# A change to a kernel

A Trainium2 kernel in raw Bass. Each change is traced through the code before it is run; then its result is given, and at the end why.

## The inputs

From the reference program:

~~~python
D_MODEL = 1024
BATCH = 1
SEQ = 1024
DEPTH = 2
PLE_DIM = 256
N_HEADS_DIFF = 4
DIFF_HEAD_DIM = 128
DIFF_HALF = DIFF_HEAD_DIM // 2
N_HEADS_FOX = 4
FOX_HEAD_DIM = 128
DIFF_W = N_HEADS_DIFF * DIFF_HEAD_DIM
FOX_W = N_HEADS_FOX * FOX_HEAD_DIM
MIX_W_EVEN = DIFF_W + FOX_W
EVEN_IN = 3 * DIFF_W + 3 * FOX_W + N_HEADS_FOX
Q_BLOCK = 128
GLA_HEADS = 4
GLA_DK = (D_MODEL // 2) // GLA_HEADS
GLA_DV = D_MODEL // GLA_HEADS
GLA_LOWRANK = 16
GLA_GATE_NORM = 16.0
GLA_CHUNK = 64
MIX_W_ODD = GLA_HEADS * GLA_DV
ODD_IN = 2 * GLA_HEADS * GLA_DK + 2 * GLA_HEADS * GLA_DV + GLA_LOWRANK
D_FF = 4 * D_MODEL
EPS = 1e-6
N_EVEN = (DEPTH + 1) // 2
N_ODD = DEPTH // 2
kernel_name = "hybrid_diff_fox_gla_trunk"
_drawn_inputs = setup_inputs
def setup_inputs(seed: int = 0) -> dict:
    key = jax.random.key(seed)
    ks = jax.random.split(key, 32)
    def nrm(k, shape, scale):
        return jax.random.normal(k, shape, jnp.float32) * scale
    def gain(k, shape):
        return 1.0 + 0.02 * jax.random.normal(k, shape, jnp.float32)
    return {
        "x": nrm(ks[0], (BATCH, SEQ, D_MODEL), 1.0),
        "p": nrm(ks[1], (DEPTH, BATCH, SEQ, PLE_DIM), 1.0),
        "norm_mix": gain(ks[2], (DEPTH, D_MODEL)),
        "norm_mlp": gain(ks[3], (DEPTH, D_MODEL)),
        "norm_ple": gain(ks[4], (DEPTH, D_MODEL)),
        "norm_final": gain(ks[5], (D_MODEL,)),
        "even_w_in": nrm(ks[6], (N_EVEN, D_MODEL, EVEN_IN), D_MODEL ** -0.5),
        "even_b_f": jax.random.uniform(ks[7], (N_EVEN, N_HEADS_FOX), jnp.float32, 1.0, 4.0),
        "lam_q1": nrm(ks[8], (N_EVEN, DIFF_HALF), 0.1),
        "lam_k1": nrm(ks[9], (N_EVEN, DIFF_HALF), 0.1),
        "lam_q2": nrm(ks[10], (N_EVEN, DIFF_HALF), 0.1),
        "lam_k2": nrm(ks[11], (N_EVEN, DIFF_HALF), 0.1),
        "diff_subln": gain(ks[12], (N_EVEN, DIFF_HEAD_DIM)),
        "even_w_o": nrm(ks[13], (N_EVEN, MIX_W_EVEN, D_MODEL), MIX_W_EVEN ** -0.5),
        "odd_w_in": nrm(ks[14], (N_ODD, D_MODEL, ODD_IN), D_MODEL ** -0.5),
        "odd_w_gk": nrm(ks[15], (N_ODD, GLA_LOWRANK, GLA_HEADS * GLA_DK), GLA_LOWRANK ** -0.5),
        "odd_b_gk": nrm(ks[16], (N_ODD, GLA_HEADS * GLA_DK), 0.1),
        "gla_onorm": gain(ks[17], (N_ODD, GLA_DV)),
        "odd_w_o": nrm(ks[18], (N_ODD, MIX_W_ODD, D_MODEL), MIX_W_ODD ** -0.5),
        "w_up": nrm(ks[19], (DEPTH, D_MODEL, D_FF), D_MODEL ** -0.5),
        "w_down": nrm(ks[20], (DEPTH, D_FF, D_MODEL), D_FF ** -0.5),
        "w_ple_gate": nrm(ks[21], (DEPTH, D_MODEL, D_MODEL), D_MODEL ** -0.5),
        "w_ple_proj": nrm(ks[22], (DEPTH, PLE_DIM, D_MODEL), PLE_DIM ** -0.5),
    }
def setup_inputs(seed=0):
    import zlib
    import numpy as np
    out = dict(_drawn_inputs(seed))
    spreads = {}
    factors = {'norm_ple': 49.634,
     'norm_final': 7.282,
     'lam_k1': 8.0,
     'lam_q2': 8.0,
     'diff_subln': 5.114,
     'odd_b_gk': 3.101,
     'gla_onorm': 30.901,
     'norm_mlp': 2.786}
    for name, (base, spread) in spreads.items():
        noise = np.random.default_rng([zlib.crc32(name.encode()), seed]).standard_normal(out[name].shape)
        drawn = base * np.exp(spread * noise) if base else spread * noise
        out[name] = __import__('jax').numpy.asarray(drawn.astype(out[name].dtype))
    for name, factor in factors.items():
        out[name] = (out[name] * factor).astype(out[name].dtype)
    return out
~~~

## The kernel

This version passes the check below. Parts that the changes do not touch are left out, as marked.

~~~python
from contextlib import ExitStack
import concourse.bass as bass
from concourse import mybir
from concourse.alu_op_type import AluOpType as ALU
F32 = mybir.dt.float32
F32R = mybir.dt.float32r
I32 = mybir.dt.int32
ACT = mybir.ActivationFunctionType
AX = mybir.AxisListType.X
ds = bass.ds
P = 128
D = 1024
SEQ = 1024
KT = D // P
HALF = SEQ // 2
NQT = SEQ // P
# ... lines 17 to 20 left out
DIFF_HEADS = 4
GLA_HEADS = 4
DK = 128
DV = 256
LOWRANK = 16
LEVELS = 7
# ... lines 27 to 29 left out
LAM_INIT = 0.8 - 0.6 * 1.0
# ... lines 31 to 58 left out
class Idx:
    def __init__(self, c, terms=()):
        self.c, self.terms = c, tuple(terms)
    def __add__(self, n):
        if isinstance(n, Idx):
            return Idx(self.c + n.c, self.terms + n.terms)
        return Idx(self.c + n, self.terms)
    def times(self, m):
        return Idx(self.c * m, [(k * m, r) for k, r in self.terms])
    def half(self):
        return Idx(self.c // 2, [(k // 2, r) for k, r in self.terms])
    @property
    def parity(self):
        assert all(k % 2 == 0 for k, _ in self.terms)
        return self.c % 2
    def at(self, add=0):
        v = self.c + add
        for k, r in self.terms:
            v = r * k + v
        return v
    def cols(self, n, scale=None, add=0):
        s = self.times(n if scale is None else scale)
        return ds(s.at(add), n)
class Chain:
    def __init__(self, eng, sem):
        self.eng, self.sem, self.base, self.n = eng, sem, Idx(0), 0
    def link(self, ins):
        self.n += 1
        ins.then_inc(self.sem, 1)
        self.eng.wait_ge(self.sem, self.base.at(self.n))
    def enter(self, reg, steps, start=0):
# ... lines 90 to 111 left out
def build_trunk(nc, x_t, p_t, panels, gains, b_f, lam_vec, g_sub, w_gk, b_gk, g_on, out_t):
    m_dram = nc.dram_tensor("level_masks", [P, 8 * P], F32, kind="Internal").ap()
    h_dram = nc.dram_tensor("h_spill", [KT, P, SEQ], F32, kind="Internal").ap()
    ctx = ExitStack()
    with ctx:
# ... lines 117 to 125 left out
        def sb(name, shape, dt=F32):
            return ctx.enter_context(nc.sbuf_tensor(name, shape, dt))
        def sem(name):
            return ctx.enter_context(nc.semaphore(name))
# ... lines 130 to 133 left out
        a_hi, a_lo, p_raw, pp = m["a_hi"], m["a_lo"], m["p_raw"], m["pp"]
# ... lines 135 to 147 left out
        v_t, c_row, q_raw, k_raw, lmask_built = m["v_t"], m["c_row"], m["q_raw"], m["k_raw"], m["lmask_built"]
        o_raw1, dec, lev, att = m["o_raw1"], m["dec"], m["lev"], m["att"]
# ... lines 150 to 158 left out
        h, prob = m["h"], m["prob"]
        q_hi, q_lo, k_hi, k_lo, v_hi, v_lo = (m[n] for n in ("q_hi", "q_lo", "k_hi", "k_lo", "v_hi", "v_lo"))
        q_t, k_t, vg_t, v_tok, b_cum, lmask = (m[n] for n in ("q_t", "k_t", "vg_t", "v_tok", "b_cum", "lmask"))
        wraw = sb("wraw", [P, 2, KT, P])
        whi = sb("whi", [P, 2, KT, P], F32R)
        wlo = sb("wlo", [P, 2, KT, P], F32R)
        rstd = sb("rstd", [P, SEQ])
        sumsq = sb("sumsq", [P, 2, HALF])
        m = overlay([("zt", [P, 2, HALF], F32), ("zs", [P, 2, HALF], F32)],
                    [("cm_hi", [P, SEQ], F32R), ("cm_lo", [P, SEQ], F32R)])
        zt, zs, cm_hi, cm_lo = m["zt"], m["zs"], m["cm_hi"], m["cm_lo"]
        ones = sb("ones", [P, P])
        ident = sb("ident", [P, P])
        ident_r = sb("ident_r", [P, P], F32R)
        mask_f = zt[:, 0, 0:P]
        mask_r = sb("mask_r", [P, P], F32R)
        negones_r = sb("negones_r", [DIFF_HEADS, P], F32R)
        gcol = sb("gcol", [P, 7 * KT])
        colc = sb("colc", [P, 64])
# ... lines 178 to 184 stand in the diff
        LAM1, LAM2 = 18, 19
        NEG, L, RL = 20, 24, 28
        C2 = 32
        EB = 40
        EPSC = 60
        MARK = 50
        gemm_ps = ctx.enter_context(nc.psum_tensor("gemm_ps", [P, 2, HALF], F32))
        s_ps = ctx.enter_context(nc.psum_tensor("s_ps", [P, 2, SEQ], F32))
        to_ps = ctx.enter_context(nc.psum_tensor("to_ps", [P, SEQ], F32))
        w_loaded = [sem("w_loaded0"), sem("w_loaded1")]
        w_hi_ready, w_lo_ready = sem("w_hi_ready"), sem("w_lo_ready")
        unit_ready, unit_free = sem("unit_ready"), sem("unit_free")
        x_hi_ready, x_lo_ready = sem("x_hi_ready"), sem("x_lo_ready")
# ... lines 198 to 204 stand in the diff
        vt_ready, v_hi_ready, v_lo_ready = sem("vt_ready"), sem("v_hi_ready"), sem("v_lo_ready")
        scores_ready, negmax_ready, exp_ready, w_ready = (sem("scores_ready"), sem("negmax_ready"),
                                                          sem("exp_ready"), sem("weights_ready"))
        coef_ready, scaled_ready = sem("coef_ready"), sem("scaled_ready")
        masks_stored, masks_loaded = sem("masks_stored"), sem("masks_loaded")
        tr_ready, tr_hi, tr_lo = sem("tr_ready"), sem("tr_hi"), sem("tr_lo")
        pv_ready, o_evacuated = sem("pv_ready"), sem("o_evacuated")
        sub_sq, sub_sum, sub_ms, sub_root, sub_done = (sem("sub_sq"), sem("sub_sum"), sem("sub_ms"),
                                                       sem("sub_root"), sem("sub_done"))
        fl_ready, fl_log = sem("fl_ready"), sem("fl_log")
        cm_hi_ready, cm_lo_ready = sem("cm_hi_ready"), sem("cm_lo_ready")
        h_loaded = [sem("h_loaded0"), sem("h_loaded1")]
        h_spilled, p_loaded, out_stored = sem("h_spilled"), sem("p_loaded"), sem("out_stored")
        p_hi_ready, p_lo_ready = sem("p_hi_ready"), sem("p_lo_ready")
        sig_ready, h_ready, final_ready, o_gated = sem("sig_ready"), sem("h_ready"), sem("final_ready"), sem("o_gated")
        gk_w, gk_sum, gk_in, gk_log = sem("gk_w"), sem("gk_sum"), sem("gk_in"), sem("gk_log")
        vtok_sum, vtok_ready = sem("vtok_sum"), sem("vtok_ready")
        dec_in, dec_exp, lev_ready, lev_sum, lev_done = (sem("dec_in"), sem("dec_exp"), sem("lev_ready"),
# ... lines 223 to 234 stand in the diff
            return slice(half * HALF, (half + 1) * HALF)
        @block.sync
        def _(sp):
            def load_panel(p):
                if not (isinstance(p.at(), int) and p.at() < 2):
                    sp.wait_ge(w_lo_ready, p.at(-1))
                sp.dma_start(wraw[:, p.parity].rearrange("p k m -> p (k m)"),
                             panels[p.cols(1)].rearrange("a p n -> p (a n)")).then_inc(w_loaded[p.parity], 16)
            def load_panels(first, count):
# ... lines 244 to 246 left out
                with sp.Fori(0, count // 2) as i:
                    for s in range(2):
                        load_panel(Idx(first + s, [(2, i)]))
            for layer, st in enumerate(PLAN):
# ... lines 251 to 256 left out
                def wo_and_residual(o, first):
                    for s in range(2):
                        load_panel(o + (st["wo"] + s))
                    if first:
                        sp.wait_ge(x_lo_ready, st["x_o"] + 16)
                        if layer == 1:
                            sp.wait_ge(h_spilled, 16 * KT)
                    src = x_t if layer == 0 else h_dram
                    for s in range(2):
                        if not (first and layer == 0):
                            sp.wait_ge(h_loaded[s], (o.half() + 4 * layer).times(16).at())
                        sp.dma_start(h[:, (o + s).cols(1)].rearrange("p a n -> p (a n)"),
                                     src[(o + s).cols(1)].rearrange("a p n -> p (a n)")).then_inc(h_loaded[s], 16)
# ... lines 270 to 278 left out
        def _(pe):
            def product(out, hi_w, lo_w, hi_x, lo_x, start, stop):
                nc.tensor.matmul(out, hi_w, hi_x, start=start, stop=False, skip_group_check=True)
                nc.tensor.matmul(out, hi_w, lo_x, start=False, stop=False, skip_group_check=True)
                return nc.tensor.matmul(out, lo_w, hi_x, start=False, stop=stop, skip_group_check=True)
            def norm_sums(n):
                pe.wait_ge(sq_added, 16 * (n + 1))
                for half in range(2):
                    nc.tensor.matmul(s_ps[:, 0, half_cols(half)], ones[:], sumsq[:, half], start=True,
                                     stop=True).then_inc(norm_sum, 1)
            def unit(p, half, hi, lo, x_base=None, k_order=range(KT), part=None):
# ... lines 290 to 295 left out
                for n, k in enumerate(k_order):
# ... lines 297 to 300 left out
                    last = product(gemm_ps[:, half], whi[:, s, k], wlo[:, s, k],
# ... lines 302 to 304 left out
            def panel(p, hi, lo, x_base=None, norm=None, k_order=range(KT)):
                for half in range(2):
                    unit(p, half, hi, lo, x_base, k_order)
                    if norm is not None and half == 0:
                        norm_sums(norm)
# ... lines 310 to 326 left out
            def attention(hd, diff, share):
# ... lines 328 to 344 left out
                def transposes(i, done, between):
                    pe.wait_ge(w_ready, hd.times(NQT).at(i + 1))
                    for g in range(GROUPS[i]):
# ... lines 348 to 353 left out
                        for j in range(4 * g, min(4 * g + 4, i + 1)):
                            last = nc.tensor.transpose(to_ps[:, (j - 4 * g) * P:(j - 4 * g + 1) * P],
                                                       prob[:, 1 if diff else i % 2, j * P:(j + 1) * P], ident[:])
                        last.then_inc(tr_ready, 1)
                def values(c):
                    pe.wait_ge(tr_lo, hd.times(GROUPS_HEAD).at(sum(GROUPS[:2 * c + 2])))
                    pe.wait_ge(o_evacuated, hd.times(4).at(c + 1))
                    for j in range(2 * c + 2):
                        q0 = P if j == 2 * c + 1 else 0
                        last = product(to_ps[:, HALF + q0:HALF + 256], v_hi[:, j], v_lo[:, j],
# ... lines 364 to 373 left out
                for t in range(NQT):
                    last = nc.tensor.transpose(to_ps[:, t * P:(t + 1) * P], v_t[:, t * P:(t + 1) * P], ident[:])
                last.then_inc(vt_ready, 1)
                fill(1)
                for i in range(NQT):
# ... lines 379 to 390 left out
                    if not diff and i == 1:
                        pe.wait_ge(sub_sq, hd.at(1 - SUB_LAG))
                        for half in range(2):
                            last = nc.tensor.matmul(s_ps[:, half, HALF:SEQ], ones[:], v_t[:, half_cols(half)],
                                                    start=True, stop=True)
                        last.then_inc(sub_sum, 1)
# ... lines 397 to 399 left out
            def gk_sums(hd):
                pe.wait_ge(gk_w, hd.at(1))
                for half in range(2):
                    last = nc.tensor.matmul(to_ps[:, half_cols(half)], wgk_h[:], gl_t[0:LOWRANK, half_cols(half)],
                                            start=True, stop=True)
                last.then_inc(gk_sum, 1)
            def gla_head(hd, share, first, v_panel, following):
                fill = filler(share, first)
                pe.wait_ge(unit_free, v_panel.times(2).at(2))
                if share.units != 8:
                    pe.wait_ge(on_ms, hd.at())
                for t in range(2):
                    for c in range(NQT):
                        last = nc.tensor.transpose(s_ps[:, t, c * P:(c + 1) * P], vg_t[:, t, c * P:(c + 1) * P], ident[:])
                last.then_inc(vtok_sum, 1)
                fill(0)
                pe.wait_ge(vtok_ready, hd.at(1))
                for lv in range(LEVELS + 1):
                    n = hd.times(LEVELS + 1)
                    if lv < LEVELS:
                        pe.wait_ge(lev_ready, hd.times(LEVELS).at(lv + 1))
                    if lv >= 2:
# ... lines 422 to 429 stand in the diff
                pe.wait_ge(ktok_in, hd.at(1))
                for c in range(NQT):
                    cs = slice(c * P, (c + 1) * P)
                    last = nc.tensor.transpose(to_ps[:, cs], k_dec[:, cs], ident[:])
                last.then_inc(ktok_sum, 1)
                fill(10)
                pe.wait_ge(ktok_ready, hd.at(1))
                pe.wait_ge(lev_done, hd.times(LEVELS + 1).at(LEVELS + 1))
                for c in range(NQT):
                    cs = slice(c * P, (c + 1) * P)
                    if c >= 1:
                        pe.wait_ge(st_ready, hd.times(NQT - 1).at(c))
                    if c < NQT - 1:
                        nc.tensor.matmul(to_ps[:, 0:DV], k_tok[:, cs], v_tok[:, c], start=True,
# ... lines 444 to 446 left out
                    for t in range(2):
                        out = s_ps[:, c % 2, t * P:(t + 1) * P]
                        last = nc.tensor.matmul(out, v_tok[:, c, t * P:(t + 1) * P], att[:, cs], start=True,
                                                stop=(c == 0))
                        if c >= 1:
                            last = nc.tensor.matmul(out, state_c(c - 1)[:, t * P:(t + 1) * P], q_dec[:, cs],
                                                    start=False, stop=True)
                    last.then_inc(gla_o, 1)
                    fill(11 + c)
# ... lines 456 to 466 stand in the diff
                st = PLAN[layer]
                stage(Idx(st["wo"]), KT, a_hi, a_lo, Idx(st["x_o"]), k_order=O_ORDER if layer == 0 else range(KT))
                def ff_chunk(c, first):
                    p = c.times(2 * KT) + st["mlp"]
                    if first:
                        stage(p, KT, b_hi, b_lo, Idx(st["x_mlp"]), st["norm"] + 1)
                    else:
                        stage(p, KT, b_hi, b_lo)
                    stage(p + KT, KT, a_hi, a_lo, c.times(16) + st["x_hid"])
                ff_chunk(Idx(0), True)
                with pe.Fori(1, CHUNKS) as c:
                    ff_chunk(Idx(0, [(1, c)]), False)
                panel(Idx(st["gate"]), b_hi, b_lo, Idx(st["x_ple"]), st["norm"] + 2)
                for j in range(4):
                    p = st["ple"] + j
                    s = p % 2
                    pe.wait_ge(w_lo_ready, p + 1)
                    if j == 0:
                        pe.wait_ge(p_lo_ready, layer + 1)
                        pe.wait_ge(norm_ms, 2 * (st["norm"] + 3))
                    half = j // 2
                    wh = whi[:, s].rearrange("p k m -> p (k m)")
                    wl = wlo[:, s].rearrange("p k m -> p (k m)")
                    for e in range(2):
                        pe.wait_ge(unit_free, 2 * p + e - 1)
                        for b in range(2):
                            for k in range(2):
                                o = k * HALF + (2 * e + b) * P
                                last = product(s_ps[:, e, half_cols(b)], wh[:, o:o + P], wl[:, o:o + P],
                                               a_hi[:, 4 + k, half_cols(half)], a_hi[:, 6 + k, half_cols(half)],
                                               k == 0, k == 1)
                        last.then_inc(unit_ready, 1)
                panel(Idx(st["gate"] + 5), b_hi, b_lo)
# ... lines 500 to 509 stand in the diff
                    attention(Idx(e, [(2, i)]), True, ATT_SHARE)
            for hd in range(DIFF_HEADS, HEADS):
                attention(Idx(hd), False, ATT_SHARE if hd < HEADS - 1 else NO_SHARE)
            rest_of_layer(0)
            st = PLAN[1]
            panel(Idx(st["mix"]), a_hi, a_lo, Idx(st["x_mix"]), st["norm"])
            gk_sums(Idx(0))
            p = Idx(st["heads"])
            for j in range(4):
                panel(p + j, a_hi, a_lo)
            gla_head(Idx(0), GLA_SHARE[8], p + 4, p + 1, True)
            with pe.Fori(1, GLA_HEADS - 1) as i:
                hd = Idx(0, [(1, i)])
                gla_head(hd, GLA_SHARE[12], hd.times(6) + (st["heads"] + 2), hd.times(6) + (st["heads"] - 1), True)
            gla_head(Idx(3), GLA_SHARE[4], Idx(st["heads"] + 20), Idx(st["heads"] + 17), False)
            for j in range(2):
                panel(Idx(st["heads"] + 22 + j), a_hi, a_lo)
            rest_of_layer(1)
            norm_sums(6)
# ... lines 529 to 535 stand in the diff
            gp.dma_start(colc[:, GON:GON + 2], g_on).then_inc(const_loaded, 16)
            gp.dma_start(wgk_all[:], w_gk).then_inc(const_loaded, 16)
            gp.dma_start(lam_in, lam_vec.rearrange("a n -> (a n)").partition_broadcast(P)).then_inc(const_loaded, 16)
            steps.link(nc.gpsimd.memset(ident[:], 0.0))
            steps.link(nc.gpsimd.affine_select(out=ident[:], in_=ident[:], compare_op=ALU.not_equal, fill=1.0,
                                               base=0, pattern=[[-1, P]], channel_multiplier=1))
            steps.link(nc.gpsimd.memset(mask_f, 0.0))
            nc.gpsimd.affine_select(out=mask_f, in_=mask_f, compare_op=ALU.is_ge, fill=MASKED,
                                    base=0, pattern=[[-1, P]], channel_multiplier=1).then_inc(gp_const, 1)
            def add_squares(n, o, half):
                a = o.times(2) + (16 * n + half)
                gp.wait_ge(sq_ready, a.at(1))
                return a
            def tile_squares(n, o, first):
                for half in range(2):
                    a = add_squares(n, o, half)
                    if first:
                        if n >= 1:
                            gp.wait_ge(norm_sum, 2 * n)
                        nc.gpsimd.tensor_copy(sumsq[:, half], zs[:, half]).then_inc(sq_added, 1)
                    else:
                        gp.wait_ge(sq_added, a.at(-1))
                        nc.gpsimd.tensor_tensor(sumsq[:, half], sumsq[:, half], zs[:, half],
                                                ALU.add).then_inc(sq_added, 1)
# ... lines 560 to 568 left out
            for lv in range(LEVELS):
# ... lines 570 to 572 left out
                steps.link(nc.gpsimd.memset(v, 1.0))
                steps.link(nc.gpsimd.memset(v[:, :, 0:half_block], 0.0))
                steps.link(nc.gpsimd.affine_select(out=v, in_=v, compare_op=ALU.is_ge, fill=0.0, base=0,
                                                   pattern=[[-2 * half_block, nb], [0, 2 * half_block]],
                                                   channel_multiplier=1))
                steps.link(nc.gpsimd.affine_select(out=v, in_=v, compare_op=ALU.is_ge, fill=0.0,
                                                   base=half_block - 1,
                                                   pattern=[[2 * half_block, nb], [0, 2 * half_block]],
                                                   channel_multiplier=-1))
            steps.link(nc.gpsimd.tensor_copy(lmask_built[:, LEVELS], ident[:]))
            gp.dma_start(m_dram, lmask_built[:].rearrange("p a n -> p (a n)")).then_inc(masks_stored, 16)
            for layer, st in enumerate(PLAN):
                if layer == 1:
                    gp.wait_ge(h_spilled, 16 * KT)
# ... lines 587 to 592 stand in the diff
                gp.dma_start(p_raw[:], p_t[layer].rearrange("k p n -> p k n")).then_inc(p_loaded, 16)
                def spill(o):
                    gp.wait_ge(h_ready, o.times(2).at(2))
                    gp.dma_start(h_dram[o.cols(1)].rearrange("a p n -> p (a n)"),
                                 h[:, o.cols(1)].rearrange("p a n -> p (a n)")).then_inc(h_spilled, 16)
                all_squares(st["norm"] + 3, spill if layer == 0 else None)
        @block.scalar
        def _(act):
            steps = Chain(act, a_step)
            A = nc.scalar.activation
            eps = colc[:, EPSC:EPSC + 1]
            def w_hi(p):
                if p.at() is not None and isinstance(p.at(), int) and p.at() >= PANELS:
                    return
                act.wait_ge(w_loaded[p.parity], p.half().times(16).at(16))
                if not (isinstance(p.at(), int) and p.at() < 2):
                    act.wait_ge(unit_ready, p.times(2).at(-2))
                A(whi[:, p.parity], wraw[:, p.parity], ACT.Copy).then_inc(w_hi_ready, 1)
            def finish(n, o, half, next_hi):
                a = o.times(2) + (16 * n + half)
                src = h[:, o.cols(1), half_cols(half)].rearrange("p a n -> p (a n)")
                if not (isinstance(a.at(), int) and a.at() < 2):
                    act.wait_ge(sq_added, a.at(-1))
                A(zs[:, half], src, ACT.Square).then_inc(sq_ready, 1)
                if next_hi is not None:
                    A(next_hi[:, o.cols(1), half_cols(half)].rearrange("p a n -> p (a n)"), src, ACT.Copy,
                      scale=gcol[:, o.cols(1, add=KT * n)]).then_inc(x_hi_ready, 1)
            def norm_root_of(n):
                for half in range(2):
                    act.wait_ge(norm_sum, 2 * n + half + 1)
                    r = rstd[:, half_cols(half)]
                    A(r, s_ps[:, 0, half_cols(half)], ACT.Ln, scale=1.0 / D, bias=eps).then_inc(norm_ms, 1)
# ... lines 625 to 635 left out
            def split_qk(hd):
                act.wait_ge(unit_free, hd.times(6).at(6))
                A(q_hi[:], q_raw[:], ACT.Copy).then_inc(qk_hi_ready, 1)
                A(k_hi[:], k_raw[:], ACT.Copy).then_inc(qk_hi_ready, 1)
# ... lines 640 to 709 left out
            def log_sigmoid_part(x, t):
                steps.link(A(t, x, ACT.Abs))
                steps.link(A(t, t, ACT.Exp, scale=-1.0))
                return A(t, t, ACT.Ln, bias=colc[0:x.shape[0], ONE:ONE + 1])
# ... lines 714 to 720 left out
            def gla_head(hd, share, first, following):
# ... lines 722 to 728 left out
                for t in range(2):
                    last = A(v_tok[:, :, t * P:(t + 1) * P], s_ps[:, t].rearrange("p (c n) -> p c n", n=P), ACT.Copy)
# ... lines 731 to 746 left out
                for t, dst in enumerate((dec, lev)):
                    last = A(dst[:], o_raw1[:, (hd.times(2) + t).cols(1)].rearrange("p a n -> p (a n)"), ACT.Square)
# ... lines 749 to 761 left out
            def rest_of_layer(layer):
# ... lines 763 to 795 left out
                def sigmoid(p, o, half):
                    act.wait_ge(unit_free, p.times(2).at(half + 1))
                    act.wait_ge(sq_added, (o.times(2) + (16 * (st["norm"] + 3) + half)).at(-1))
                    A(zs[:, half], zt[:, half], ACT.Sigmoid).then_inc(sig_ready, 1)
# ... lines 800 to 802 left out
                def gate(o):
# ... lines 804 to 807 left out
                    w_hi(p + 2)
                act.wait_ge(p_loaded, 16 * (layer + 1))
                A(a_hi[:, 4:6], p_raw[:], ACT.Copy).then_inc(p_hi_ready, 1)
                for half in range(2):
                    sigmoid(Idx(st["gate"]), Idx(0), half)
                for j in range(5):
                    w_hi(Idx(st["gate"] + 2 + j))
                for half in range(2):
                    finish_gated(Idx(0), half)
                gate(Idx(1))
                with act.Fori(1, KT // 2 - 1) as i:
                    for s in range(2):
                        gate(Idx(s, [(2, i)]))
                for o in (KT - 2, KT - 1):
                    gate(Idx(o))
# ... lines 823 to 847 stand in the diff
            split_gates(Idx(DIFF_HEADS))
            for hd in range(DIFF_HEADS, HEADS):
                attention(Idx(hd), False, ATT_SHARE if hd < HEADS - 1 else NO_SHARE, hd < HEADS - 1)
            rest_of_layer(0)
            st = PLAN[1]
            w_hi(Idx(st["mix"] + 2))
            gk_logs(Idx(0))
            for j in range(4):
                w_hi(Idx(st["heads"] + 2 + j))
            gla_head(Idx(0), GLA_SHARE[8], Idx(st["heads"] + 4), True)
            with act.Fori(1, GLA_HEADS - 1) as i:
# ... lines 859 to 861 left out
                steps.leave(GLA_HEADS - 2, 2)
# ... lines 863 to 868 left out
        def _(dve):
            steps = Chain(dve, v_step)
            V = nc.vector
            def w_lo(p):
                if isinstance(p.at(), int) and p.at() >= PANELS:
                    return
                dve.wait_ge(w_hi_ready, p.at(1))
                V.tensor_tensor(wlo[:, p.parity], wraw[:, p.parity], whi[:, p.parity],
                                ALU.subtract).then_inc(w_lo_ready, 1)
            def tile_of(t, o, half):
                return t[:, o.cols(1), half_cols(half)].rearrange("p a n -> p (a n)")
            def split_lo(n, o, half, x, hi, lo):
                dve.wait_ge(x_hi_ready, x.at(1))
                V.scalar_tensor_tensor(tile_of(lo, o, half), tile_of(h, o, half), gcol[:, o.cols(1, add=KT * n)],
                                       tile_of(hi, o, half), ALU.mult, ALU.subtract).then_inc(x_lo_ready, 1)
            def norm_scale(n):
# ... lines 885 to 900 stand in the diff
                for n, (raw, hi, lo) in enumerate(((q_raw, q_hi, q_lo), (k_raw, k_hi, k_lo))):
                    dve.wait_ge(qk_hi_ready, hd.times(2).at(n + 1))
                    V.tensor_tensor(lo[:], raw[:], hi[:], ALU.subtract).then_inc(qk_lo_ready, 1)
            def split_gates(hd):
                dve.wait_ge(cm_hi_ready, hd.at(1 - DIFF_HEADS))
                V.scalar_tensor_tensor(cm_lo[0:DIFF_HEADS], c_row[0:DIFF_HEADS],
                                       ident[0:DIFF_HEADS, hd.cols(1, add=-DIFF_HEADS)],
                                       cm_hi[0:DIFF_HEADS], ALU.mult, ALU.subtract).then_inc(cm_lo_ready, 1)
            def split_o(src, pos, o):
                for half in range(2):
                    dve.wait_ge(x_hi_ready, pos.times(2).at(half + 1))
                    V.tensor_tensor(tile_of(a_lo, o, half), tile_of(src, o, half), tile_of(a_hi, o, half),
                                    ALU.subtract).then_inc(x_lo_ready, 1)
# ... lines 914 to 1000 left out
            def evacuate_vqk(p, u):
                half = u % 2
                dst = (vg_t[:, 0], vg_t[:, 1], q_t[:], k_t[:])[u // 2][:, half_cols(half)]
# ... lines 1004 to 1023 left out
            def gla_head(hd, share, first, following):
# ... lines 1025 to 1032 left out
                if following:
                    V.tensor_copy(wgk_h[:], wgk_all[:, (hd + 1).cols(DK)]).then_inc(gk_w, 1)
                def decays(lv):
                    hb = 64 >> lv
                    b = b_cum[:].rearrange("p (b n) -> p b n", n=2 * hb)
                    d = dec[:].rearrange("p (b n) -> p b n", n=2 * hb)
                    ref = b[:, :, hb - 1:hb].to_broadcast([P, SEQ // (2 * hb), hb])
                    V.tensor_tensor(d[:, :, 0:hb], ref, b[:, :, 0:hb], ALU.subtract)
                    V.tensor_tensor(d[:, :, hb:2 * hb], b[:, :, hb:2 * hb], ref, ALU.subtract).then_inc(dec_in, 1)
                def level(lv):
                    hb = 64 >> lv
                    dve.wait_ge(dec_exp, hd.times(LEVELS + 2).at(lv + 1))
                    if lv >= 1:
                        dve.wait_ge(lev_sum, hd.times(LEVELS + 1).at(lv))
                    d, t, kk, qq = (a[:].rearrange("p (b n) -> p b n", n=2 * hb) for a in (dec, lev, k_t, q_t))
                    V.tensor_tensor(t[:, :, 0:hb], d[:, :, 0:hb], kk[:, :, 0:hb], ALU.mult)
                    V.tensor_tensor(t[:, :, hb:2 * hb], d[:, :, hb:2 * hb], qq[:, :, hb:2 * hb],
                                    ALU.mult).then_inc(lev_ready, 1)
                    dve.wait_ge(lev_ready, hd.times(LEVELS).at(lv + 1))
                def place(lv):
                    dve.wait_ge(lev_sum, hd.times(LEVELS + 1).at(lv + 1))
# ... lines 1054 to 1062 stand in the diff
                    if lv + 1 < LEVELS:
                        decays(lv + 1)
                    else:
                        V.memset(colc[:, MARK + 1:MARK + 2], 0.0).then_inc(dec_in, 1)
                    if lv >= 1:
                        place(lv - 1)
                    take(1 + lv)
                place(LEVELS - 1)
                dve.wait_ge(dec_exp, hd.times(LEVELS + 2).at(LEVELS + 1))
                steps.link(V.tensor_tensor(q_dec[:], q_t[:], dec[:], ALU.mult))
                b = b_cum[:].rearrange("p (c n) -> p c n", n=P)
                V.tensor_tensor(dec[:].rearrange("p (c n) -> p c n", n=P),
                                b[:, :, P - 1:P].to_broadcast([P, NQT, P]), b, ALU.subtract).then_inc(dec_in, 1)
                dve.wait_ge(dec_exp, hd.times(LEVELS + 2).at(LEVELS + 2))
                V.tensor_tensor(k_dec[:], k_t[:], dec[:], ALU.mult).then_inc(ktok_in, 1)
                place(LEVELS)
                for c in range(NQT):
                    take(11 + c)
                    if c < NQT - 1:
                        dve.wait_ge(st_sum, hd.times(NQT - 1).at(c + 1))
                        if c == 0:
                            V.tensor_copy(state_c(0), to_ps[:, 0:DV]).then_inc(st_ready, 1)
                        else:
                            V.scalar_tensor_tensor(state_c(c), state_c(c - 1), colc[:, EB + c:EB + c + 1],
                                                   to_ps[:, 0:DV], ALU.mult, ALU.add).then_inc(st_ready, 1)
                        dve.wait_ge(st_ready, hd.times(NQT - 1).at(c + 1))
                    dve.wait_ge(gla_o, hd.times(NQT).at(c + 1))
                    V.tensor_copy(o_raw1[:, hd.times(2).cols(2, scale=1), c * P:(c + 1) * P],
                                  s_ps[:, c % 2, 0:DV].rearrange("p (t n) -> p t n", n=P)).then_inc(gla_o_free, 1)
# ... lines 1092 to 1098 left out
                for t in range(2):
                    o = o_raw1[:, (hd.times(2) + t).cols(1)].rearrange("p a n -> p (a n)")
                    last = V.tensor_tensor(o, o, dec[:], ALU.mult)
# ... lines 1102 to 1109 left out
            def rest_of_layer(layer):
# ... lines 1111 to 1175 left out
                V.tensor_tensor(a_hi[:, 6:8], p_raw[:], a_hi[:, 4:6], ALU.subtract).then_inc(p_lo_ready, 1)
# ... lines 1177 to 1179 left out
                for j in range(4):
                    for e in range(2):
                        o = 4 * (j % 2) + 2 * e
                        dve.wait_ge(unit_ready, 2 * (st["ple"] + j) + e + 1)
                        V.tensor_copy(pp[:, o:o + 2, half_cols(j // 2)],
                                      s_ps[:, e].rearrange("p (a n) -> p a n", n=HALF)).then_inc(unit_free, 1)
# ... lines 1186 to 1191 left out
                with dve.Fori(1, KT // 2 - 1) as i:
                    steps.enter(i, 4, 1)
                    for s in range(2):
                        gate(Idx(s, [(2, i)]))
                    steps.leave(KT // 2 - 2, 4)
                for o in (KT - 2, KT - 1):
                    gate(Idx(o))
                next_lo(Idx(KT - 1), 1)
            V.memset(ones[:], 1.0).then_inc(const_ready, 1)
            V.memset(colc[:, QS:QS + DIFF_HEADS], 64 ** -0.5).then_inc(o_evacuated, 1)
# ... lines 1202 to 1224 stand in the diff
                dve.wait_ge(unit_ready, half + 1)
# ... lines 1226 to 1240 stand in the diff
                for e in range(2):
                    attention(Idx(e, [(2, i)]), True, ATT_SHARE, True)
                steps.leave(DIFF_HEADS // 2, links)
            split_gates(Idx(DIFF_HEADS))
            dve.wait_ge(masks_stored, 16)
            for hd in range(DIFF_HEADS, HEADS):
                attention(Idx(hd), False, ATT_SHARE if hd < HEADS - 1 else NO_SHARE, hd < HEADS - 1)
            rest_of_layer(0)
            st = PLAN[1]
            norm_scale(st["norm"])
            for half in range(2):
                dve.wait_ge(unit_ready, 2 * st["mix"] + half + 1)
                V.tensor_tensor(gl_t[0:LOWRANK, half_cols(half)], bank(half, LOWRANK), rstd[0:LOWRANK, half_cols(half)],
                                ALU.mult).then_inc(unit_free, 1)
# ... lines 1255 to 1281 left out
def kernel(**inputs):
# ... lines 1283 to 1286 left out
    def panel(w):
        k, n = w.shape
        return w.reshape(k // P, P, n // P, P).transpose(2, 1, 0, 3).reshape(n // P, P, -1)
# ... lines 1290 to 1301 left out
    cols = lambda w, c: panel(w[:, c:c + P])
    stream = [panel(padded(even[:, 6 * W:]))]
    for hd in range(HEADS):
# ... lines 1305 to 1316 left out
    gains = [g for i in range(2) for g in (a["norm_mix"][i], a["norm_mlp"][i], a["norm_ple"][i])]
# ... lines 1318 to 1339 left out
~~~

## The check

Each version is built for the chip and then run in the instruction-level simulator with its race detector on. The run must end, and the outputs must be finite and agree with the reference within bounds. A version can fail by a data race, a semaphore race, a deadlock, NaN or inf, wrong values, a read of memory that it has not written, or a refusal by the build. The simulator fills memory that was never written with NaN and refuses most reads of bytes that still belong to an earlier tile. The race detector takes semaphore waits and drains, with what follows from them, as order. Queue order serves between TensorE's matmuls and transposes, except in the row-tile case below; on another engine it does not order a compute instruction's write after an earlier compute instruction's read, whatever the distance. It also counts as data races, when nothing orders them, two engines on one PSUM bank and 32-partition quadrant, reads included; two matmuls from different row tiles of one tiling mode into one bank and quadrant; and two Pool instructions in which different Q7 cores both read or both write the same 16 partitions, the cores being counted from each operand's start partition. A wait on an engine's compute instruction covers its earlier compute instructions. Most reads of SBUF or PSUM bytes last written under another tensor's name are refused, padding included.

## Change 1, to the kernel above

~~~diff
--- before.py
+++ after.py
@@ -178,7 +178,7 @@
         state = sb("state", [P, 2, DV])
         wgk_all = sb("wgk_all", [LOWRANK, GLA_HEADS * DK])
         wgk_h = sb("wgk_h", [LOWRANK, DK])
-        lam_in = zs[:, 1, 0:256]
+        lam_in = k_raw[:, 0:256]
         QS = 0
         ONE, NEGLAM = 8, 9
         GSUB, BF, BGK, GON = 10, 11, 12, 16
@@ -198,7 +198,7 @@
         sq_ready, sq_added = sem("sq_ready"), sem("sq_added")
         norm_sum, norm_ms, norm_root = sem("norm_sum"), sem("norm_ms"), sem("norm_root")
         x_loaded = [sem(f"x_loaded{o}") for o in range(KT)]
-        const_loaded, const_ready = sem("const_loaded"), sem("const_ready")
+        gains_loaded, const_loaded, const_ready = sem("gains_loaded"), sem("const_loaded"), sem("const_ready")
         gp_const, lam_exp, ph_ready = sem("gp_const"), sem("lam_exp"), sem("ph_ready")
         v_step, a_step, g_step = sem("v_step"), sem("a_step"), sem("g_step")
         qk_hi_ready, qk_lo_ready = sem("qk_hi_ready"), sem("qk_lo_ready")
@@ -223,12 +223,16 @@
                                                          sem("lev_sum"), sem("lev_done"))
         ktok_in, ktok_sum, ktok_ready = sem("ktok_in"), sem("ktok_sum"), sem("ktok_ready")
         gla_o, gla_o_free, st_sum, st_ready = sem("gla_o"), sem("gla_o_free"), sem("st_sum"), sem("st_ready")
-        on_sq, on_sum, on_ms, on_root = sem("on_sq"), sem("on_sum"), sem("on_ms"), sem("on_root")
+        on_sq, on_added, on_sum = sem("on_sq"), sem("on_added"), sem("on_sum")
+        on_ms, on_root = sem("on_ms"), sem("on_root")
         block = ctx.enter_context(nc.Block())
         def task(hd, i, mp, diff):
             if diff:
                 return hd.times(2 * NQT) + (2 * i + mp)
             return hd.times(NQT) + (DIFF_HEADS * NQT + i)
+        def second_halves(a, lv):
+            hb = 64 >> lv
+            return a.rearrange("p (b n) -> p b n", n=2 * hb)[:, :, hb:2 * hb]
         def state_c(c):
             return state[:, c % 2]
         def half_cols(half):
@@ -422,8 +426,11 @@
                         pe.wait_ge(lev_done, n.at(lv - 1))
                     for c in range(NQT):
                         cs = slice(c * P, (c + 1) * P)
-                        kk, qq = (lev, lev) if lv < LEVELS else (k_t, q_t)
-                        last = nc.tensor.matmul(s_ps[:, lv % 2, cs], kk[:, cs], qq[:, cs], start=True, stop=True)
+                        if lv < LEVELS:
+                            last = nc.tensor.matmul(second_halves(s_ps[:, lv % 2, cs], lv), lev[:, cs],
+                                                    second_halves(lev[:, cs], lv), start=True, stop=True)
+                        else:
+                            last = nc.tensor.matmul(s_ps[:, lv % 2, cs], k_t[:, cs], q_t[:, cs], start=True, stop=True)
                     last.then_inc(lev_sum, 1)
                     fill(1 + lv)
                 fill(9)
@@ -456,11 +463,10 @@
                 if following:
                     gk_sums(hd + 1)
                 fill(19)
-                pe.wait_ge(on_sq, hd.at(1))
-                for half in range(2):
-                    for t, sq in enumerate((dec, lev)):
-                        last = nc.tensor.matmul(s_ps[:, 0, half_cols(half)], ones[:], sq[:, half_cols(half)],
-                                                start=(t == 0), stop=(t == 1))
+                pe.wait_ge(on_added, hd.at(1))
+                for half in range(2):
+                    last = nc.tensor.matmul(s_ps[:, 0, half_cols(half)], ones[:], dec[:, half_cols(half)],
+                                            start=True, stop=True)
                 last.then_inc(on_sum, 1)
                 fill(20)
             def rest_of_layer(layer):
@@ -500,10 +506,20 @@
                 stage(Idx(st["gate"] + 6), KT - 2, b_hi, b_lo)
             st = PLAN[0]
             pe.wait_ge(const_ready, 1)
-            pe.wait_ge(gp_const, 1)
-            panel(Idx(st["mix"]), a_hi, a_lo, Idx(st["x_mix"]), st["norm"])
+            for k in range(KT):
+                for p in range(2):
+                    if k == 0:
+                        pe.wait_ge(w_lo_ready, p + 1)
+                    for half in range(2):
+                        pe.wait_ge(x_lo_ready, 2 * k + half + 1)
+                        out = gemm_ps[:, half] if p == 0 else to_ps[:, half_cols(half)]
+                        last = product(out, whi[:, p, k], wlo[:, p, k], a_hi[:, k, half_cols(half)],
+                                       a_lo[:, k, half_cols(half)], k == 0, k == KT - 1)
+                        if k == KT - 1:
+                            last.then_inc(unit_ready, 1)
+            norm_sums(st["norm"])
             pe.wait_ge(ph_ready, 1)
-            for j in range(3):
+            for j in range(1, 3):
                 panel(Idx(st["heads"] + j), a_hi, a_lo)
             with pe.Fori(0, DIFF_HEADS // 2) as i:
                 for e in range(2):
@@ -529,7 +545,7 @@
         @block.gpsimd
         def _(gp):
             steps = Chain(gp, g_step)
-            gp.dma_start(gcol[:], gains).then_inc(const_loaded, 16)
+            gp.dma_start(gcol[:], gains).then_inc(gains_loaded, 16)
             gp.dma_start(colc[:, GSUB:GSUB + 1], g_sub).then_inc(const_loaded, 16)
             gp.dma_start(colc[0:DIFF_HEADS, BF:BF + 1], b_f).then_inc(const_loaded, 16)
             gp.dma_start(colc[:, BGK:BGK + GLA_HEADS], b_gk).then_inc(const_loaded, 16)
@@ -587,6 +603,9 @@
                     gp.wait_ge(x_lo_ready, st["x_mix"] + 16)
                     gp.wait_ge(masks_stored, 16)
                     gp.dma_start(lmask[:].rearrange("p a n -> p (a n)"), m_dram).then_inc(masks_loaded, 16)
+                    with gp.Fori(0, GLA_HEADS) as hd:
+                        gp.wait_ge(on_sq, hd + 1)
+                        nc.gpsimd.tensor_tensor(dec[:], dec[:], lev[:], ALU.add).then_inc(on_added, 1)
                 all_squares(st["norm"] + 1)
                 all_squares(st["norm"] + 2)
                 gp.wait_ge(unit_ready, 2 * st["gate"])
@@ -823,25 +842,29 @@
                 norm_root_of(st["norm"] + 3)
             for o in range(KT):
                 act.dma_start(h[:, o], x_t[o]).then_inc(x_loaded[o], 16)
-            act.wait_ge(const_loaded, 16 * 7)
             act.wait_ge(gp_const, 1)
             A(ident_r[:], ident[:], ACT.Copy)
             A(mask_r[:], mask_f, ACT.Copy)
-            act.wait_ge(const_ready, 2)
+            act.wait_ge(const_ready, 1)
             A(negones_r[:], ones[0:DIFF_HEADS], ACT.Copy, scale=-1.0).then_inc(ph_ready, 1)
-            A(colc[:, LAM1:LAM1 + 2], colc[:, LAM1:LAM1 + 2], ACT.Exp).then_inc(lam_exp, 1)
-            w_hi(Idx(0))
+            act.wait_ge(gains_loaded, 16)
             for o in range(KT):
                 act.wait_ge(x_loaded[o], 16)
                 for half in range(2):
                     finish(0, Idx(o), half, a_hi)
-            w_hi(Idx(1))
+                if o == 0:
+                    w_hi(Idx(0))
+                    w_hi(Idx(1))
             norm_root_of(0)
-            for p in range(2, 6):
-                w_hi(Idx(p))
-            split_qk(Idx(0))
+            act.wait_ge(const_ready, 2)
+            A(colc[:, LAM1:LAM1 + 2], colc[:, LAM1:LAM1 + 2], ACT.Exp).then_inc(lam_exp, 1)
+            w_hi(Idx(2))
+            w_hi(Idx(3))
             act.wait_ge(fl_ready, 1)
             log_sigmoid_part(prob[0:DIFF_HEADS, 0], prob[0:DIFF_HEADS, 1]).then_inc(fl_log, 1)
+            w_hi(Idx(4))
+            split_qk(Idx(0))
+            w_hi(Idx(5))
             with act.Fori(0, DIFF_HEADS // 2) as i:
                 for e in range(2):
                     attention(Idx(e, [(2, i)]), True, ATT_SHARE, True)
@@ -885,16 +908,17 @@
                 dve.wait_ge(norm_root, 2 * n + 2)
             def bank(half, rows=P):
                 return gemm_ps[0:rows, half]
-            def evacuate_raw(hd, u):
+            def evacuate_raw(hd, u, src=None):
                 p = hd.times(3) + (PLAN[0]["heads"] + u // 2)
                 half = u % 2
+                src = bank(half) if src is None else src
                 dve.wait_ge(unit_ready, p.times(2).at(half + 1))
                 dst = (q_raw, k_raw, v_t)[u // 2][:, half_cols(half)]
                 if u < 2:
-                    V.scalar_tensor_tensor(dst, bank(half), colc[:, hd.cols(1, add=QS)],
+                    V.scalar_tensor_tensor(dst, src, colc[:, hd.cols(1, add=QS)],
                                            rstd[:, half_cols(half)], ALU.mult, ALU.mult).then_inc(unit_free, 1)
                 else:
-                    V.tensor_tensor(dst, bank(half), rstd[:, half_cols(half)], ALU.mult).then_inc(unit_free, 1)
+                    V.tensor_tensor(dst, src, rstd[:, half_cols(half)], ALU.mult).then_inc(unit_free, 1)
                 if half:
                     w_lo(p + 2)
             def split_qk(hd):
@@ -1054,9 +1078,14 @@
                     if lv >= 1:
                         dve.wait_ge(lev_done, hd.times(LEVELS + 1).at(lv))
                     V.memset(colc[:, MARK + 2 + lv:MARK + 3 + lv], 0.0)
+                    hb, lo = (64 >> lv, 64 >> lv) if lv < LEVELS else (P, 0)
+                    shape = [P, NQT, P // (lo + hb), lo + hb]
+                    split = dict(c=NQT, n=lo + hb)
                     mask = lmask[:, lv:lv + 1].bitcast(I32).to_broadcast([P, NQT, P])
-                    V.copy_predicated(att[:].rearrange("p (c n) -> p c n", n=P), mask,
-                                      s_ps[:, lv % 2].rearrange("p (c n) -> p c n", n=P)).then_inc(lev_done, 1)
+                    mask = mask.rearrange("p c (b n) -> p c b n", n=lo + hb)[:, :, :, lo:]
+                    V.copy_predicated(att[:].rearrange("p (c b n) -> p c b n", **split)[:, :, :, lo:], mask,
+                                      s_ps[:, lv % 2].rearrange("p (c b n) -> p c b n", **split)[:, :, :, lo:]
+                                      ).then_inc(lev_done, 1)
                 decays(0)
                 for lv in range(LEVELS):
                     level(lv)
@@ -1202,23 +1231,19 @@
             V.memset(colc[:, QS + DIFF_HEADS:QS + HEADS], 128 ** -0.5)
             V.memset(colc[:, EPSC:EPSC + 1], EPS)
             steps.link(V.memset(colc[:, ONE:ONE + 1], 1.0))
-            dve.wait_ge(const_loaded, 16 * 7)
+            dve.wait_ge(gains_loaded, 16)
+            for o in range(KT):
+                for half in range(2):
+                    split_lo(0, Idx(o), half, Idx(2 * o + half), a_hi, a_lo)
+                if o == 0:
+                    w_lo(Idx(0))
+                    w_lo(Idx(1))
+            dve.wait_ge(const_loaded, 16 * 6)
             for t in range(2):
-                steps.link(V.tensor_tensor(zt[:, 1, t * 64:(t + 1) * 64], lam_in[:, 2 * t * 64:(2 * t + 1) * 64],
+                steps.link(V.tensor_tensor(k_raw[:, 256 + t * 64:256 + (t + 1) * 64], lam_in[:, 2 * t * 64:(2 * t + 1) * 64],
                                            lam_in[:, (2 * t + 1) * 64:(2 * t + 2) * 64], ALU.mult))
-            V.tensor_reduce(colc[:, LAM1:LAM1 + 2], zt[:, 1, 0:128].rearrange("p (t n) -> p t n", t=2), AX,
+            V.tensor_reduce(colc[:, LAM1:LAM1 + 2], k_raw[:, 256:384].rearrange("p (t n) -> p t n", t=2), AX,
                             ALU.add).then_inc(const_ready, 1)
-            w_lo(Idx(0))
-            for o in range(KT):
-                for half in range(2):
-                    split_lo(0, Idx(o), half, Idx(2 * o + half), a_hi, a_lo)
-            dve.wait_ge(lam_exp, 1)
-            steps.link(V.tensor_tensor(colc[:, NEGLAM:NEGLAM + 1], colc[:, LAM2:LAM2 + 1], colc[:, LAM1:LAM1 + 1],
-                                       ALU.subtract))
-            steps.link(V.tensor_scalar(colc[:, NEGLAM:NEGLAM + 1], colc[:, NEGLAM:NEGLAM + 1], LAM_INIT, None,
-                                       ALU.subtract))
-            steps.link(V.tensor_scalar(colc[:, GSUB:GSUB + 1], colc[:, GSUB:GSUB + 1], 1.0 - LAM_INIT, None, ALU.mult))
-            w_lo(Idx(1))
             norm_scale(0)
             F = DIFF_HEADS
             for half in range(2):
@@ -1226,15 +1251,25 @@
                 V.tensor_tensor(prob[0:F, 0, half_cols(half)], bank(half, F), rstd[0:F, half_cols(half)],
                                 ALU.mult).then_inc(unit_free, 1)
             w_lo(Idx(2))
-            for u in range(6):
-                evacuate_raw(Idx(0), u)
-            split_qk(Idx(0))
+            for u in range(2):
+                evacuate_raw(Idx(0), u, to_ps[:, half_cols(u)])
+            dve.wait_ge(unit_free, 2)
             V.tensor_scalar(prob[0:F, 0], prob[0:F, 0], colc[0:F, BF:BF + 1], None, ALU.add).then_inc(fl_ready, 1)
-            V.memset(c_row[:], 0.0)
+            dve.wait_ge(lam_exp, 1)
+            steps.link(V.tensor_tensor(colc[:, NEGLAM:NEGLAM + 1], colc[:, LAM2:LAM2 + 1], colc[:, LAM1:LAM1 + 1],
+                                       ALU.subtract))
+            steps.link(V.tensor_scalar(colc[:, NEGLAM:NEGLAM + 1], colc[:, NEGLAM:NEGLAM + 1], LAM_INIT, None,
+                                       ALU.subtract))
+            steps.link(V.tensor_scalar(colc[:, GSUB:GSUB + 1], colc[:, GSUB:GSUB + 1], 1.0 - LAM_INIT, None, ALU.mult))
             dve.wait_ge(fl_log, 1)
             log_sigmoid(prob[0:F, 0], prob[0:F, 1], 1.0)
             steps.link(V.memset(prob[0:F, 0], 1.0))
-            steps.link(V.tensor_tensor_scan(c_row[0:F], prob[0:F, 0], prob[0:F, 1], 0.0, ALU.mult, ALU.add))
+            V.tensor_tensor_scan(c_row[0:F], prob[0:F, 0], prob[0:F, 1], 0.0, ALU.mult, ALU.add)
+            for u in range(2, 4):
+                evacuate_raw(Idx(0), u)
+            split_qk(Idx(0))
+            for u in range(4, 6):
+                evacuate_raw(Idx(0), u)
             with dve.Fori(0, DIFF_HEADS // 2) as i:
                 links = 2 * NQT
                 steps.enter(i, links)
~~~

### Trace

1. The hunks in order.
 - `lam_in` moves from `zs[:, 1, 0:256]` to `k_raw[:, 0:256]`.
 - New semaphores `gains_loaded` and `on_added`; new helper `second_halves`.
 - GLA level matmuls write and stream only second half-blocks of `s_ps[:, lv % 2, cs]` and `lev`.
 - The `on_sum` matmuls read `dec` alone, after `on_added`.
 - PE startup runs panels 0 and 1 together, k outermost, into `gemm_ps` and `to_ps`; `gp_const` wait gone.
 - Pool: gains DMA gets its own semaphore; a four-trip loop adds `lev` into `dec`.
 - ACT startup is reordered and its `const_loaded` wait removed.
 - `evacuate_raw` takes `src`; `place` uses 4-D views.
 - DVE startup is reordered; `V.memset(c_row[:], 0.0)` and the link on the scan go.

2. Lambda vectors in `k_raw`. The Pool-issued DMA writes columns 0..255 under the name `k_raw`. DVE waits `const_loaded, 16 * 6`. Increments on that semaphore now are g_sub, b_f, b_gk, g_on, w_gk and lam_vec: six, so 96 means all landed. The products go to columns 256..383, each linked, before the reduce reads them. Does the later write of `k_raw` by `evacuate_raw(Idx(0), 2)` race with these reads? The reduce increments `const_ready` to 2, ACT waits for 2 and increments `lam_exp`, and DVE runs `dve.wait_ge(lam_exp, 1)` before u = 2. Ordered. `lmask_built` is filled by Pool while `k_raw` is live in the old version too, with DVE's first `masks_stored` wait only before the fox heads; the overlay lines are left out, but sharing would already have collided there.

3. ACT startup. `ident_r` and `mask_r` follow `gp_const`; `ones` follows `const_ready` 1, which is its own memset. `finish` reads `gcol` after `gains_loaded` and `h` after `x_loaded[o]`. `zs` no longer holds lambda data, so its first Square has no reader to respect. Does `norm_root_of(0)` read `EPSC` unordered, now that `const_ready, 2` comes after it? It waits `norm_sum`; PE issues those sums after waiting `x_lo_ready` 16, and those increments are DVE instructions behind the EPSC memset. A wait on an engine's compute instruction covers its earlier compute instructions, so the read is ordered. `ONE` is covered the same way.

4. PE startup. At k = 0, p = 0 PE waits `w_lo_ready` 1 and `x_lo_ready` 1, then 2; at p = 1, `w_lo_ready` 2. DVE does the two tile-0 `split_lo`, then `w_lo(0)` and `w_lo(1)`; ACT does tile 0, then `w_hi(0)`, `w_hi(1)`, which wait only on the loads. At k = 7 the waits are 15 and 16. No cycle. Four accumulation groups are open at once: `gemm_ps[:, 0]`, `gemm_ps[:, 1]` and the two 512-column halves of `to_ps`. Can one start flag spoil another group? The Trainium skill's PSUM page says first_mm clears bits over the 2 KiB bank of the output. Each half is 2 KiB, so each group has its own bank. At k = 7 the increments come as panel 0 halves (1, 2) and panel 1 halves (3, 4), which match `half + 1` and `p.times(2).at(half + 1)` with p = 1.

5. The removed `gp_const` wait on PE. The startup matmuls read no ident; the first transposes come after `ph_ready`, whose producer ACT waited for `gp_const`. Closed.

6. Handshakes for panels 2 to 5.
 - DVE frees units 0 and 1 (`unit_free` 2), does `w_lo(2)`, then evacuates units 2 and 3 from `to_ps` (4) and does `w_lo(3)`.
 - ACT has `w_hi(2)`, needing `unit_ready` 2, and `w_hi(3)`, needing 4. Both come from step 4 without DVE's help.
 - Panel 2 raises `unit_ready` to 6, and ACT's `w_hi(4)` needs 6 after `fl_log`.
 - `fl_ready` depends on prob and `unit_free` 2 only, so ACT gets past it.
 - DVE waits `lam_exp` (already before `w_hi(2)`), `fl_log`, then u = 2, 3 give `unit_free` 6 and `w_lo(4)`.
 - ACT `split_qk` needs 6, DVE `split_qk` follows, PE panel 3 gives 8, `w_hi(5)` needs 8, `w_lo(5)` follows.
 The wait lines of `unit` are left out; by the ple pattern unit 4 needs `unit_free` 3, which DVE supplies from `to_ps` after `norm_scale(0)`, fed by `norm_sums` already issued. No cycle.

7. The `fl` read of prob. `dve.wait_ge(unit_free, 2)` can be met only by the two prob writes, since the queue is FIFO and those are the first two increments. The in-place add is ordered.

8. `c_row` without the memset and link. The printed DVE reader takes `c_row[0:DIFF_HEADS]`, and `negones_r` has four rows, so the contraction spans rows 0..3, which the scan writes. The ACT split of `cm_hi` is left out; the printed half reads only `cm_hi[0:DIFF_HEADS]`. DVE's own read of `c_row` follows `cm_hi_ready`, after two trips of attention. Does dropping the link leave prob open to overwrite by the first exp? Exp must follow DVE's max of the scores, issued behind the scan, and the names `negmax_ready` and `exp_ready` give that handshake; its lines are left out. `steps` counts its own links, so the Chain stays consistent.

9. GLA levels. At lv = 0, hb = 64: one run of 64 columns per chunk; lv = 3: hb = 8, eight runs of 8; lv = 6: hb = 1, 64 single columns at step 2. Output and moving shapes agree at `[P, nb, hb]`. The mask is built with `v[:, :, 0:half_block]` zeroed, so first-half query columns were never taken. `place` reads `lo:` with lo = hb, exactly the columns written. At lv = 7, n = 128, lo = 0 and the plain matmul writes everything. Hence no stale PSUM reaches `att`. The start flag clears bits, not data, and every matmul is its own group.

10. Legality of the 4-D views in `copy_predicated`. Beyond partitions there are three free dims: `[8, nb, hb]`, the mask with step 0 on c. The skill counts dims after the partition as step/num pairs, up to 4-D, and names a three-operand layout of three 3-D patterns. Three free dims fit that, although the skill does not name the layout of this instruction. The unused `shape` is harmless.

11. The Pool add. ACT writes `dec` and `lev` squares, the last carrying `on_sq`; Pool waits `hd + 1`, i.e. 1, 2, 3, 4, adds in SBUF, and PE waits `on_added` at the same numbers. PE's `on_sum` then carries order to whoever overwrites: the norm root that refills `dec`, then next head's `decays(0)`. Could Pool be needed elsewhere meanwhile? Its next work is `all_squares(st["norm"] + 1)`, whose squares come after the output projection, and the lmask DMA is issued before the loop. Core-to-partition mapping is the same for every trip. The sum of squares is unchanged up to rounding.

12. Weighing. No step leads to a failure. The riskiest new access is the `to_ps` panel with `EPSC` read early; `pe.wait_ge(x_lo_ready, 2 * k + half + 1)` closes the order, and separate banks close the accumulation. Residual doubt lies in the 4-D predicated copy and the unseen reader of `c_row`. The forecast is a pass.

Verdict before the run: it passes the check (chance of passing: 82 in 100).

### Result

The version passed the check.

## Why change 1 passed

A near version failed with a data race:

~~~text
RaceCondition: Single-core race (core 0)
WRITE(zs) without proper synchronization with prior op WRITE(zs) that updates const_loaded to 96, but this WRITE only waited on const_loaded >= 0. The prior op is SDMA packets on SWDGE queue 0 (qPoolDynamic) engines 0,1,2,3,4,5,6,7,8,9,10,11,12,13,14,15 (#6 on engine 0).
Prior Instruction I-7515 :  PL DMACopy out=[dt.float32@zs_set+512:[[1024, 128], [1, 256]]] in=[dt.float32@lam_vec_set:[[0, 128], [1, 256]]] queue=qPoolDynamic mode=Copy oob_is_err=True cce_op=AluOpType.bypass single_packet=False ant_dge_precooked=False  update:S[const_loaded]+=16
[cut]
~~~

From that version to this one:

~~~diff
--- before.py
+++ after.py
@@ -179,5 +179,5 @@
         wgk_all = sb("wgk_all", [LOWRANK, GLA_HEADS * DK])
         wgk_h = sb("wgk_h", [LOWRANK, DK])
-        lam_in = zs[:, 1, 0:256]
+        lam_in = k_raw[:, 0:256]
         QS = 0
         ONE, NEGLAM = 8, 9
@@ -860,8 +860,8 @@
             A(colc[:, LAM1:LAM1 + 2], colc[:, LAM1:LAM1 + 2], ACT.Exp).then_inc(lam_exp, 1)
             w_hi(Idx(2))
+            w_hi(Idx(3))
             act.wait_ge(fl_ready, 1)
             log_sigmoid_part(prob[0:DIFF_HEADS, 0], prob[0:DIFF_HEADS, 1]).then_inc(fl_log, 1)
-            for p in range(3, 5):
-                w_hi(Idx(p))
+            w_hi(Idx(4))
             split_qk(Idx(0))
             w_hi(Idx(5))
@@ -1241,7 +1241,7 @@
             dve.wait_ge(const_loaded, 16 * 6)
             for t in range(2):
-                steps.link(V.tensor_tensor(zt[:, 1, t * 64:(t + 1) * 64], lam_in[:, 2 * t * 64:(2 * t + 1) * 64],
+                steps.link(V.tensor_tensor(k_raw[:, 256 + t * 64:256 + (t + 1) * 64], lam_in[:, 2 * t * 64:(2 * t + 1) * 64],
                                            lam_in[:, (2 * t + 1) * 64:(2 * t + 2) * 64], ALU.mult))
-            V.tensor_reduce(colc[:, LAM1:LAM1 + 2], zt[:, 1, 0:128].rearrange("p (t n) -> p t n", t=2), AX,
+            V.tensor_reduce(colc[:, LAM1:LAM1 + 2], k_raw[:, 256:384].rearrange("p (t n) -> p t n", t=2), AX,
                             ALU.add).then_inc(const_ready, 1)
             norm_scale(0)
~~~

The place most easily broken is the scratch for the lambda vectors. This change removes ACT's `act.wait_ge(const_loaded, 16 * 7)` and lets `finish` start after `gains_loaded` and `x_loaded[o]`. `finish` writes `A(zs[:, half], src, ACT.Square)`, so nothing makes ACT wait for the `lam_vec` DMA before that write.

In the near version `lam_in` was still `zs[:, 1, 0:256]`. The message shows that DMA writing `zs` at offset 512 (half 1), raising `const_loaded` to 96, and another write of `zs` that "only waited on const_loaded >= 0". The later instruction is cut; it is likely the Square of half 1. The rule, from the message: a write over a DMA's destination needs to be ordered after that DMA's completion, by a wait or drain or what follows from them; the Trainium skill's DMA page likewise counts data as landed only at the full increment.

Here `lam_in = k_raw[:, 0:256]`, and the products sit in `k_raw[:, 256:384]`. DVE reads them after `dve.wait_ge(const_loaded, 16 * 6)`, six increments of 16. The next printed writer of `k_raw` is `evacuate_raw` for u = 2 and 3, on DVE after `dve.wait_ge(lam_exp, 1)`, which ACT raises only after `const_ready` 2 from the reduce. In the kernel before the change, ACT's wait for 112 ahead of every `finish` protected `zs`.

On a chip. No chip run of this version is shown, and a pass in the simulator leaves that open.

The trace in hindsight. The forecast was right. Steps 2 and 3 decided it: step 2 orders the DMA, the reads and the refill of `k_raw`; step 3 sees that `zs` "no longer holds lambda data".

Step 6 is false in "`fl_ready` depends on prob and `unit_free` 2 only": DVE reaches that add only after `evacuate_raw` for u = 1, which ends in `w_lo(3)` and its wait for `w_hi_ready` 4. ACT gets past `act.wait_ge(fl_ready, 1)` because `w_hi(Idx(3))` stands before it; in the near version it stood after it, by the code a cycle, which the message does not report. Step 6's "without DVE's help" is also too strong, since the startup matmuls wait for `x_lo_ready` and `w_lo_ready` from DVE. The counts 1, 2, 3, 4 of step 11 recount correctly.

Recounted: six `const_loaded` increments give 96; units 0 to 3 give `unit_ready` 4; `to_ps` halves are 512 fp32, 2 KiB each.

Step 7 assumes the prob writes make the first two `unit_free` increments; the printed startup agrees. Steps 6 and 8 rest partly on left-out lines: the waits in `unit`, the attention handshake, the `c_row` reader. The pass settles, in the simulator, the doubts over `c_row` and the 4-D predicated copy.

To carry over. When a startup wait on constant DMAs is removed or split, check each DMA destination that shares a buffer with early compute, and find the wait that orders that engine's first write there after the DMA's full count.
